# A change to a kernel

A Trainium2 kernel in raw Bass. Each change is traced through the code before it is run; then its result is given, and at the end why.

## The inputs

From the reference program:

~~~python
D_MODEL = 1024
BATCH = 1
SEQ = 1024
DEPTH = 1
DEC_BATCH = 8
DEC_SEQ = 1
PAST_LEN = 2048
PAGE_SIZE = 128
HEAD_DIM = 64
N_Q_HEADS = 8
N_KV_HEADS = 2
GQA_GROUP = N_Q_HEADS // N_KV_HEADS
WINDOW = 128
ROT_DIM = HEAD_DIM // 4
ROPE_THETA = 500000.0
N_HGRN_HEADS = 8
HGRN_DK = 64
HGRN_DV = 64
HGRN_CHUNK = 64
D_ATTN = N_Q_HEADS * HEAD_DIM
D_KV = N_KV_HEADS * HEAD_DIM
D_HGRN_K = N_HGRN_HEADS * HGRN_DK
D_HGRN = N_HGRN_HEADS * HGRN_DV
D_MIX = D_ATTN + D_HGRN
IN_SPLITS = (D_ATTN, D_KV, D_KV, D_HGRN_K, D_HGRN_K, D_HGRN, D_HGRN)
IN_COLS = sum(IN_SPLITS)
D_FF = 2816
EPS = 1e-6
NEG_INF = -1e30
kernel_name = "hymba_swa_sink_hgrn2_macaron_step"
_drawn_inputs = setup_inputs
def setup_inputs(seed: int = 0) -> dict:
    key = jax.random.key(seed)
    ks = jax.random.split(key, 24)
    f32 = jnp.float32
    def w(k, shape, fan_in):
        return jax.random.normal(k, shape, f32) * fan_in ** -0.5
    def gain(k, shape):
        return 1.0 + 0.05 * jax.random.normal(k, shape, f32)
    win_keep = min(WINDOW, PAST_LEN)
    return {
        "x_prompt": jax.random.normal(ks[0], (BATCH, SEQ, D_MODEL), f32),
        "x_sample": jax.random.normal(ks[1], (DEC_BATCH, DEC_SEQ, D_MODEL), f32),
        "cache_win_k": jax.random.normal(ks[2], (DEPTH, DEC_BATCH, win_keep, N_KV_HEADS, HEAD_DIM), f32),
        "cache_win_v": jax.random.normal(ks[3], (DEPTH, DEC_BATCH, win_keep, N_KV_HEADS, HEAD_DIM), f32),
        "state_hgrn": 0.3 * jax.random.normal(ks[4], (DEPTH, DEC_BATCH, N_HGRN_HEADS, HGRN_DK, HGRN_DV), f32),
        "ffn1_pre_g": gain(ks[5], (DEPTH, D_MODEL)),
        "ffn1_post_g": gain(ks[6], (DEPTH, D_MODEL)),
        "ffn1_w_gu": w(ks[7], (DEPTH, D_MODEL, 2 * D_FF), D_MODEL),
        "ffn1_w_down": w(ks[8], (DEPTH, D_FF, D_MODEL), D_FF),
        "mix_pre_g": gain(ks[9], (DEPTH, D_MODEL)),
        "mix_post_g": gain(ks[10], (DEPTH, D_MODEL)),
        "w_in": w(ks[11], (DEPTH, D_MODEL, IN_COLS), D_MODEL),
        "attn_sinks": 0.5 * jax.random.normal(ks[12], (DEPTH, N_Q_HEADS), f32),
        "hgrn_lb": 0.1 * jax.random.normal(ks[13], (DEPTH + 1, D_HGRN_K), f32),
        "hgrn_out_g": gain(ks[14], (DEPTH, HGRN_DV)),
        "w_out": w(ks[15], (DEPTH, D_MIX, D_MODEL), D_MIX),
        "ffn2_pre_g": gain(ks[16], (DEPTH, D_MODEL)),
        "ffn2_post_g": gain(ks[17], (DEPTH, D_MODEL)),
        "ffn2_w_gu": w(ks[18], (DEPTH, D_MODEL, 2 * D_FF), D_MODEL),
        "ffn2_w_down": w(ks[19], (DEPTH, D_FF, D_MODEL), D_FF),
    }
def setup_inputs(seed=0):
    import zlib
    import numpy as np
    out = dict(_drawn_inputs(seed))
    spreads = {}
    factors = {'attn_sinks': 8.0, 'ffn2_post_g': 3.614}
    for name, (base, spread) in spreads.items():
        noise = np.random.default_rng([zlib.crc32(name.encode()), seed]).standard_normal(out[name].shape)
        drawn = base * np.exp(spread * noise) if base else spread * noise
        out[name] = __import__('jax').numpy.asarray(drawn.astype(out[name].dtype))
    for name, factor in factors.items():
        out[name] = (out[name] * factor).astype(out[name].dtype)
    return out
~~~

## The kernel

This version passes the check below. Parts that the changes do not touch are left out, as marked.

~~~python
from contextlib import ExitStack
import numpy as np
import concourse.bass as bass
from concourse import mybir
F32 = mybir.dt.float32
F32R = mybir.dt.float32r
U32 = mybir.dt.uint32
BF16 = mybir.dt.bfloat16
ALU = mybir.AluOpType
ACT = mybir.ActivationFunctionType
AX_X = mybir.AxisListType.X
P = 128
D_MODEL, D_FF = 1024, 2816
N_PROMPT, N_SAMPLE, PAST_LEN = 1024, 8, 2048
TOK = N_PROMPT + N_SAMPLE
NG = 3
GW = TOK // NG
KT = D_MODEL // P
HT = D_FF // P
HEAD, N_HEADS, N_KV, GQA = 64, 8, 2, 4
WINDOW, ROT, THETA = 128, 16, 500000.0
EPS, NEG = 1e-6, -2.0 ** 100
CH = 128
N_CH = N_PROMPT // CH
TPH = 4
POOL_TILES = 3
IN_TILES = 22
F_MIN = 2.0 ** -32
LEVELS = (8, 16, 32, 64)
SUB = 8
FFN_STEPS = HT // 2
FFN_GRANULES, FFN_UNITS = 6, 4 * NG + NG * KT
G_IN = FFN_STEPS * FFN_GRANULES
G_OUT = G_IN + IN_TILES
OUT_TILES = NG * KT
G_FFN2 = G_OUT + OUT_TILES
U_IN = FFN_STEPS * FFN_UNITS
U_OUT = U_IN + NG * IN_TILES
U_FFN2 = U_OUT + NG * KT
UNIT_CREDIT, EVAC_CREDIT, READY_CREDIT = FFN_UNITS, NG, 3
T_K, T_V, T_Q, T_F, T_G = 0, 1, 2, 6, 18
# ... lines 42 to 44 left out
BODIES, BODY_UNITS = 8, 5
V_GAIN = {"ffn1_pre": 0, "ffn1_post": 8, "mix_pre": 16, "mix_post": 24, "ffn2_pre": 32, "ffn2_post": 40}
V_LB0, V_LB1, V_OUTG, V_SINK, V_SINKP, NV = 48, 52, 56, 57, 65, 66
M_LVL, M_SUB, NM = 0, 512, 640
# ... lines 49 to 61 left out
def build(nc, ins, outs):
    ctx = ExitStack()
    with ctx:
# ... lines 65 to 70 left out
        def put(name, shape, dt, offset=None):
            size = (2 if dt == BF16 else 4) * int(np.prod(shape[1:]))
            if offset is None:
                offset = at[0]
                at[0] += (size + 31) // 32 * 32
            assert offset + size <= end, (name, offset + size - end)
            return nc.alloc_sbuf_tensor_at(name, shape, dt, offset=offset)
# ... lines 78 to 80 left out
        ident = put("ident", [P, P], F32)
        ones = put("ones", [P, P], F32)
# ... lines 83 to 86 left out
        w_hi = [put(f"w_hi{s}", [P, 1024], F32R) for s in range(2)]
        w_lo = [put(f"w_lo{s}", [P, 1024], F32R) for s in range(2)]
        x_at = at[0]
        x_hi = put("x_hi", [P, NG, KT, GW], F32R)
        x_lo = put("x_lo", [P, NG, KT, GW], F32R)
        x_end = zone = at[0]
        y = put("y", [P, NG, KT, GW], F32)
        resid = put("resid", [P, NG, KT, GW], F32)
        h_at = at[0]
        h = put("h", [P, NG, 4, GW], F32R)
        sq_bufs = [put("sq_a", [P, KT, GW], F32), put("sq_b", [P, KT, GW], F32, h_at + 4 * GW * 4)]
# ... lines 98 to 104 left out
        rms_y = put("rms_y", [P, 2, GW], F32, silu_at + (NG + 1) * GW * 4)
        at[0] = zone
        sm = put("sm", [P, 2, GQA * 2 * CH], F32)
# ... lines 108 to 112 left out
        band_b = put("band_b", [P, 2 * CH], BF16)
        A = put("A", [P, N_HEADS, CH], F32)
# ... lines 115 to 121 stand in the diff
        state = put("state", [P, TPH, HEAD], F32)
        g_end = put("g_end", [P, TPH], F32)
        mx = put("mx", [P, 2, GQA], F32)
        nm = put("nm", [P, 2, GQA], F32)
        es = put("es", [P, 2, GQA], F32)
        rsum = put("rsum", [P, 2, GQA], F32)
        rden = put("rden", [P, 2, GQA], F32)
        f_s = put("f_s", [P, TPH, N_SAMPLE], F32)
        kg_s = put("kg_s", [P, TPH, N_SAMPLE], F32)
        hi_s = put("hi_s", [P, TPH, N_SAMPLE], F32)
        v_s = put("v_s", [P, N_SAMPLE], F32)
        Q = put("Q", [P, TPH, TOK], F32)
        HQ = put("HQ", [P, TPH, TOK], F32)
        fk_at = at[0]
        FK = put("FK", [P, 5, TOK], F32)
        KR = put("KR", [P, TOK], F32)
        F, KG, HI, v_raw, HG = (FK[:, 0], FK[:, 3]), (FK[:, 1], FK[:, 4]), FK[:, 2], FK[:, 4], FK[:, 0:4]
# ... lines 139 to 147 left out
        x2_hi, x2_lo = x_at + 4 * 2 * KT * GW, x_at + 4 * (NG + 2) * KT * GW
        state_s = put("state_s", [P, TPH, N_SAMPLE, HEAD], F32, x2_hi)
        k_win_s = put("k_win_s", [P, N_SAMPLE, WINDOW], F32, x2_lo)
        v_win_s = put("v_win_s", [P, N_SAMPLE, P], F32, x2_lo + 4096)
        kv_s = put("kv_s", [P, TPH, N_SAMPLE, HEAD], F32, fk_at + 4 * 4 * TOK)
        s_at = [zone + 4 * (NG + 1) * KT * GW]
        def scratch(name, shape):
            buf = put(name, shape, F32, s_at[0])
            s_at[0] += 4 * int(np.prod(shape[1:]))
# ... lines 157 to 168 stand in the diff
        raw_full = [sem(f"raw_full{s}") for s in range(3)]
# ... lines 170 to 182 stand in the diff
        resid_full = [sem(f"resid_full{g}") for g in range(NG)]
# ... lines 184 to 195 stand in the diff
        def _(sp):
            sp.dma_start(resid[:, 0], ins["x"][0]).then_inc(resid_full[0], 16)
            sp.dma_start(vecs[:], ins["vecs"]).then_inc(S["consts_in"], 16)
            sp.dma_start(ident[:], ins["ident"]).then_inc(S["consts_in"], 16)
# ... lines 200 to 240 left out
            def load_out(k, after=2):
                sp.wait_ge(S["w_ready"], G_OUT + k + after)
                sp.dma_start((o_raw if k % 3 == 2 and k < 2 * KT else raw[k % 3])[:], ins["w_out"][k % KT]).then_inc(raw_full[k % 3], 16)
# ... lines 244 to 250 stand in the diff
            sp.dma_start(o_raw[:], ins["w_out"][2]).then_inc(raw_full[2], 16)
            sp.wait_ge(S["st_done"], BODIES)
# ... lines 253 to 297 left out
        def _(pe):
            pe.sem_inc(S["unit_done"], UNIT_CREDIT)
# ... lines 300 to 426 left out
            def body(i):
# ... lines 428 to 479 left out
                def scores(h):
                    for j in range(2):
                        for n in range(2):
                            mm = nc.tensor.matmul(PS[:, 4 + n, j * w:(j + 1) * w], Q[half(n), 2 * h + j, c * CH:(c + 1) * CH],
# ... lines 484 to 498 stand in the diff
                    if h == 0:
# ... lines 500 to 503 left out
                    for a in range(na):
                        for n in range(2):
                            mm = nc.tensor.matmul(PS[half(n), 6, h * 2 * CH:(h + 1) * 2 * CH], v_tok[:, k0 + a, half(n)], pv[:, n, a],
# ... lines 507 to 576 left out
            def out_units(k0, k1):
                for k in range(k0, k1):
                    g = k // KT
                    pe.wait_ge(S["w_ready"], READY_CREDIT + G_OUT + k + 1)
                    if k % KT == 0:
                        pe.wait_ge(S["cat_lo_a"], g + 1)
                        pe.wait_ge(S["cat_lo_h"], g + 1)
                    if k == 0:
                        pe.wait_ge(S["unit_evac"], EVAC_CREDIT + U_OUT)
                    hi, lo = (o_hi, o_lo) if k % 3 == 2 and k < 2 * KT else (w_hi[k % 3], w_lo[k % 3])
                    unit(k % 3, U_OUT + k, [((hi[:, j * P:(j + 1) * P], lo[:, j * P:(j + 1) * P]),
                                             (x_hi[:, g, j, :], x_lo[:, g, j, :])) for j in range(KT)])
# ... lines 589 to 595 stand in the diff
                                              start=True, stop=True)
                mm.then_inc(S["s_scored"], 1)
            def sample_outputs():
                pe.wait_ge(S["qf_done"], 1)
                pe.wait_ge(S["smp_in"], 48)
                nc.tensor.matmul(PS[:, 7, 0:TPH * N_SAMPLE], head_ones[:], qk_s[:].rearrange("p t b -> p (t b)"), start=True, stop=True)
                for t in range(TPH):
                    for b in range(N_SAMPLE):
                        for o in range(2):
                            at_ = t * N_SAMPLE + b
                            mm = nc.tensor.matmul(PS[half(o), 6, at_:at_ + 1], state_s[half(o), t, b, :], qf[half(o), t, b:b + 1],
                                                  start=True, stop=True)
                mm.then_inc(S["s_o_done"], 1)
# ... lines 609 to 615 stand in the diff
                                              hv_s[0:N_SAMPLE, :].rearrange("b (t o v) -> b o t v", o=2, v=HEAD)[:, o],
                                              start=True, stop=True)
                mm.then_inc(S["kvp_done"], 1)
            def sample_attend():
                pe.wait_ge(S["pTs_done"], 1)
                pe.wait_ge(S["vrow_in"], 16)
                for b in range(N_SAMPLE):
                    for n in range(2):
                        at_ = n * N_SAMPLE + b
# ... lines 625 to 632 left out
            for j in range(TPH):
                tr = nc.tensor.transpose(PS[0:N_SAMPLE, 5, j * P:(j + 1) * P], hi_s[:, j, :], ident[:])
            tr.then_inc(S["s_turned"], 1)
            out_units(1, 2)
# ... lines 637 to 677 stand in the diff
        @block.gpsimd
        def _(pool):
            nc.gpsimd.memset(ones[:], 1.0).then_inc(S["ones_done"], 1)
# ... lines 681 to 692 left out
                def fold(g):
                    n = ("S", b + 1, g)
                    q = sq_bufs[sq_no[n]]
                    pool.wait_ge(S["sq_done"], norm_no[n] + 1)
                    nc.gpsimd.tensor_tensor(q[:, 0:KT // 2], q[:, 0:KT // 2], q[:, KT // 2:], ALU.add).then_inc(S["sq_folded"], 1)
# ... lines 698 to 738 left out
                nc.gpsimd.tensor_tensor(dd[:, 6], dd[:, 6], batch(KG[t % 2], b), ALU.mult).then_inc(S["kd_done"], 1)
# ... lines 740 to 742 left out
            for i in range(BODIES):
                body(i)
            def low_attention(g):
# ... lines 746 to 761 stand in the diff
            nc.gpsimd.tensor_tensor(state_s[:].rearrange("p t b v -> p (t b) v"), state_s[:].rearrange("p t b v -> p (t b) v"),
                                    f_s[:].rearrange("p t b -> p (t b)").unsqueeze(2).broadcast_to([P, TPH * N_SAMPLE, HEAD]),
                                    ALU.mult).then_inc(S["sdec_done"], 1)
            pool.wait_ge(S["kv_done"], 1)
# ... lines 766 to 781 stand in the diff
                    gain(o % 3, (30 if o == 2 else 41) + 2 * i + o // 3, V_GAIN["ffn2_pre"])
        @block.scalar
        def _(act):
# ... lines 785 to 809 left out
                def square_y(g):
                    act.wait_ge(S["unit_evac"], EVAC_CREDIT + y_evac[g])
                    square(("F", b, g), y[:, g])
# ... lines 813 to 818 left out
                def square_x(g):
                    square(("S", b + 1, g), resid[:, g])
# ... lines 821 to 957 left out
            def hi_attention(g):
                act.wait_ge(S["attc_done"], BODIES if g else BODIES - 1)
                nc.scalar.activation(x_hi[:, g, 0:TPH], gs(Q, g), ACT.Copy).then_inc(S["cat_hi_a"], 1)
            def hi_hgrn(g):
                act.wait_ge(S["ch_done"], g + 1)
                nc.scalar.activation(x_hi[:, g, TPH:], gs(HQ, g), ACT.Copy).then_inc(S["cat_hi_h"], 1)
            def silu_gates(g):
                nc.scalar.activation(gs(HG, g), gs(HG, g), ACT.Silu).then_inc(S["cg_done"], 1)
            def body(i):
# ... lines 967 to 972 left out
                def exponentials(h):
                    act.wait_ge(S["es_ready"], 2 * i + h + 1)
                    if i:
                        act.wait_ge(S["pt_done"], 2 * i + h - 1)
                    nc.scalar.activation(es[:, h, :], es[:, h, :], ACT.Exp).then_inc(S["es_done"], 1)
                    for q in range(GQA):
# ... lines 979 to 991 stand in the diff
                        act.wait_ge(S["att_done"], 2 * i + h)
                    nc.scalar.activation(pT[:, 0:4 * w].rearrange("p (n c) -> p n c", n=2), PS[:, 4:6, 0:2 * w],
                                         ACT.Copy).then_inc(S["ptc_done"], 1)
# ... lines 995 to 1019 left out
                nc.scalar.activation(g_end[:], gb[:, :, CH - 1], ACT.Exp).then_inc(S["gend_done"], 1)
                exponentials(0)
# ... lines 1022 to 1028 stand in the diff
                    head_log(0, 2, TPH, 6)
                    head_exp(0, 2)
                act.wait_ge(S["kdt_done"], i + 1)
                nc.scalar.activation(kdT[:], PS[:, 7, :], ACT.Copy).then_inc(S["kdtc_done"], 1)
# ... lines 1033 to 1050 stand in the diff
                act.wait_ge(S["o_done"], i + 1)
                nc.scalar.activation(batch(HQ[:, t], b), PS[:, 7, :].rearrange("p (j c) -> p j c", j=TPH),
                                     ACT.Copy).then_inc(S["oc_done"], 1)
# ... lines 1054 to 1059 left out
            ST = slice(N_PROMPT, TOK)
            def out_split(k):
                dst, src = (o_hi, o_raw) if k % 3 == 2 and k < 2 * KT else (w_hi[k % 3], raw[k % 3])
                use = (33, 33, 22)[k % 3] + k // 3
                act.wait_ge(raw_full[k % 3], 16 * use + 16)
                act.wait_ge(S["unit_done"], UNIT_CREDIT + U_OUT + k - 2)
                nc.scalar.activation(dst[:], src[:], ACT.Copy).then_inc(S["w_hi_done"], 1)
# ... lines 1067 to 1078 stand in the diff
            out_split(2)
            head_squares(1)
            act.wait_ge(S["s_turned"], 1)
# ... lines 1082 to 1085 left out
            hi_attention(1)
            act.wait_ge(S["css_done"], 3)
# ... lines 1088 to 1095 stand in the diff
            head_squares(2)
            act.wait_ge(S["s_max"], 1)
            nc.scalar.activation(st_s[0:64, 3:4], st_s[0:64, 3:4], ACT.Exp).then_inc(S["s_exp"], 1)
# ... lines 1099 to 1106 left out
            nc.scalar.activation(pT_s[:], PS[:, 3, 0:64], ACT.Copy).then_inc(S["pTs_done"], 1)
            out_split(10)
# ... lines 1109 to 1148 stand in the diff
        @block.vector
        def _(dve):
            seq = Seq(dve, S["dve_seq"])
            dve.sem_inc(S["unit_evac"], EVAC_CREDIT)
            dve.sem_inc(S["w_ready"], READY_CREDIT)
# ... lines 1154 to 1158 left out
            def split_lo(n, s):
                dve.wait_ge(S["w_hi_done"], n + 1)
                nc.vector.tensor_tensor(w_lo[s][:], raw[s][:], w_hi[s][:].bitcast(F32), ALU.subtract)\
                    .then_inc(S["w_ready"], 1)
            def fold(n):
                q = sq_bufs[sq_no[n]]
                dve.wait_ge(S["sq_done"], norm_no[n] + 1)
                nc.vector.tensor_tensor(q[:, 0:KT // 2], q[:, 0:KT // 2], q[:, KT // 2:], ALU.add).then_inc(S["y_folded"], 1)
# ... lines 1167 to 1169 left out
                nc.vector.tensor_tensor(y[:, g], y[:, g], rb, ALU.mult).then_inc(S["y_scaled"], 1)
# ... lines 1171 to 1207 left out
                            nc.vector.tensor_tensor(silu_g[:, g], PS[:, v % 3, :GW], rms[:, g], ALU.mult).then_inc(S["unit_evac"], 1)
# ... lines 1209 to 1211 left out
                            nc.vector.tensor_tensor(prod[:, g], PS[:, v % 3, :GW], rms[:, g], ALU.mult).then_inc(S["unit_evac"], 1)
# ... lines 1213 to 1258 left out
                        nc.vector.tensor_tensor(y[:, g, m, :], y[:, g, m, :], PS[:, d % 3, :GW], ALU.add).then_inc(S["unit_evac"], 1)
# ... lines 1260 to 1384 left out
            def head_scaled(g):
                dve.wait_ge(S["crms_done"], g + 1)
                nc.vector.tensor_tensor(gs(HQ, g), gs(HQ, g), c_root[:], ALU.mult).then_inc(S["co_done"], 1)
            def head_gated(g):
                dve.wait_ge(S["co_done"], g + 1)
                dve.wait_ge(S["cg_done"], g + 1)
                nc.vector.scalar_tensor_tensor(gs(HQ, g), gs(HQ, g), vecs[:, V_OUTG:V_OUTG + 1], gs(HG, g),
                                               ALU.mult, ALU.mult).then_inc(S["ch_done"], 1)
            def low_hgrn(g):
                dve.wait_ge(S["cat_hi_h"], g + 1)
                nc.vector.tensor_tensor(x_lo[:, g, TPH:], gs(HQ, g), x_hi[:, g, TPH:].bitcast(F32),
                                        ALU.subtract).then_inc(S["cat_lo_h"], 1)
            def body(i):
# ... lines 1398 to 1440 left out
                def sub_max(h):
# ... lines 1442 to 1446 left out
                    seq(nc.vector.scalar_tensor_tensor(per(mx), per(mx), HEAD ** -0.5, sinks, ALU.mult, ALU.max))
                    seq(nc.vector.tensor_scalar(nm[:, h, :], mx[:, h, :], -1.0, None, ALU.mult))
                    nc.vector.tensor_tensor(per(es), sinks, per(mx), ALU.subtract).then_inc(S["es_ready"], 1)
# ... lines 1450 to 1456 stand in the diff
                    if i:
                        dve.wait_ge(S["o_done"], i)
                    dve.wait_ge(S["gend_done"], i + 1)
# ... lines 1460 to 1502 left out
                over(1)
# ... lines 1504 to 1514 stand in the diff
                    level(i + 1, 2)
# ... lines 1516 to 1520 left out
            ST = slice(N_PROMPT, TOK)
            def out_split(k):
                hi, lo, src = (o_hi, o_lo, o_raw) if k % 3 == 2 and k < 2 * KT else (w_hi[k % 3], w_lo[k % 3], raw[k % 3])
                dve.wait_ge(S["w_hi_done"], G_OUT + k + 1)
                nc.vector.tensor_tensor(lo[:], src[:], hi[:].bitcast(F32), ALU.subtract).then_inc(S["w_ready"], 1)
            def out_evac(k):
                dve.wait_ge(S["unit_done"], UNIT_CREDIT + U_OUT + k + 1)
                nc.vector.tensor_copy(y[:, k // KT, k % KT, :], PS[:, k % 3, :GW]).then_inc(S["unit_evac"], 1)
            def scaled(g):
                dve.wait_ge(S["rms_done"], norm_no[("F", 1, g)] + 1)
                rb = rms_y[:, g % 2, :].unsqueeze(1).broadcast_to([P, KT, GW])
                nc.vector.tensor_tensor(y[:, g], y[:, g], rb, ALU.mult).then_inc(S["y_scaled"], 1)
            def added(g):
                dve.wait_ge(S["y_scaled"], NG + g + 1)
                dve.wait_ge(resid_full[g], 32)
                for m in range(KT):
                    st = nc.vector.scalar_tensor_tensor(resid[:, g, m, :], y[:, g, m, :], GAIN_F[1][:, m:m + 1],
# ... lines 1538 to 1547 stand in the diff
            nc.vector.tensor_tensor(qk_s[:], HQ[:, :, ST], kg_s[:], ALU.mult).then_inc(S["qf_done"], 1)
            dve.wait_ge(S["att_done"], 2 * BODIES)
            dve.wait_ge(S["win_out"], 32)
            nc.vector.tensor_copy(pick[0:N_SAMPLE], ident[0:N_SAMPLE, 0:N_SAMPLE].unsqueeze(2).broadcast_to([N_SAMPLE, N_SAMPLE, HEAD]))\
# ... lines 1552 to 1643 stand in the diff
    s, t = np.arange(CH)[:, None], np.arange(CH)[None]
    mixc = np.zeros((P, NM), np.float32)
    for i, b in enumerate(LEVELS):
# ... lines 1647 to 1666 left out
def kernel(**inputs):
# ... lines 1668 to 1671 left out
    arrays = {"x": c(x.reshape(NG, GW, KT, P).transpose(0, 3, 2, 1))}
# ... lines 1673 to 1683 left out
    q, k, v, hq, hf, hi, hg = np.split(w_in, np.cumsum([512, 128, 128, 512, 512, 512])[:6], axis=1)
# ... lines 1685 to 1687 left out
    arrays["w_in"] = c(w_in.reshape(KT, P, IN_TILES, P).transpose(2, 1, 0, 3)).reshape(IN_TILES, P, KT * P)
    w_out = inputs["w_out"][0]
    w_att = w_out[:512].reshape(N_KV, GQA, HEAD, D_MODEL).transpose(1, 0, 2, 3).reshape(512, D_MODEL)
# ... lines 1691 to 1697 stand in the diff
    arrays.update(tables())
    nc = bacc.Bacc("TRN2", target_bir_lowering=False, num_devices=1)
    ins = {k: nc.dram_tensor("in_" + k, v.shape, F32, kind="ExternalInput").ap() for k, v in arrays.items()}
# ... lines 1701 to 1711 left out
    sp = r["out_state"].reshape(2, HEAD, TPH, HEAD).transpose(2, 0, 1, 3).reshape(1, 1, N_HEADS, HEAD, HEAD)
# ... lines 1713 to 1717 left out
~~~

## The check

Each version is built for the chip and then run in the instruction-level simulator with its race detector on. The run must end, and the outputs must be finite and agree with the reference within bounds. A version can fail by a data race, a semaphore race, a deadlock, NaN or inf, wrong values, a read of memory that it has not written, or a refusal by the build. The simulator fills memory that was never written with NaN and refuses most reads of bytes that still belong to an earlier tile.

## Change 1, to the kernel above

~~~diff
--- before.py
+++ after.py
@@ -115,7 +115,6 @@
         v_at = at[0]
         V = put("V", [P, N_CH, P], F32)
         kdT = put("kdT", [P, TPH * CH], F32)
-        diag = put("diag", [P, GQA, CH], F32)
         v_tok = put("v_tok", [P, N_CH, P], F32)
         St = put("St", [P, 2 * TPH, HEAD], F32)
         state_at = at[0]
@@ -157,12 +156,12 @@
             assert s_at[0] <= state_at
             return buf
         hv_s = scratch("hv_s", [P, N_HEADS * HEAD])
-        pick = scratch("pick", [P, N_SAMPLE, HEAD])
         v_row = scratch("v_row", [P, P])
         sT = scratch("sT", [P, 2 * N_SAMPLE * GQA])
         pT_s = scratch("pT_s", [P, 2 * N_SAMPLE * GQA])
         p_s = scratch("p_s", [P, WINDOW])
         st_s = scratch("st_s", [P, 6])
+        pick = put("pick", [P, N_SAMPLE, HEAD], F32, zone + 4 * KT * GW)
         qf = put("qf", [P, TPH, N_SAMPLE], F32, x2_hi + 8192)
         qk_s = put("qk_s", [P, TPH, N_SAMPLE], F32, x2_hi + 8192 + 128)
         PS = ctx.enter_context(nc.psum_tensor("PS", [P, 8, 512], F32))
@@ -170,13 +169,13 @@
         for n in ("consts_in w_gained w_hi_done w_ready unit_done unit_evac x_split_lo x_split_hi x_new y_scaled "
                   "sq_done ss_done sq_folded y_folded root_done rms_done spilled gain_done ones_done y_zero silu_done "
                   "h_ready mixc_in rope_in smp_in out_in win_out sig_done fmax_done ln_done rot_done rot_read roped vtp_done "
-                  "vtok_done scan_done vt_done vc_done gend_done a_done kd_done diag_done "
+                  "vtok_done scan_done vt_done vc_done gend_done a_done kd_done divided "
                   "band_done dif0 dif1 dif2 dif3 dif4 dif5 dec0 dec1 dec2 dec3 dec4 dec5 dec6 dec7 qk0 qk1 qk2 qk3 qk4 qk7 "
                   "lvl0 lvl1 lvl2 lvl3 lvl4 "
                   "kdt_done kdtc_done o_done oc_done s_done st_done mem_zero sc_done es_ready es_done "
                   "exp_done rd_done pt_done ptc_done att_done attc_done csq_done css_done croot_done "
                   "crms_done co_done cg_done ch_done cat_hi_a cat_hi_h cat_lo_a cat_lo_h x_split_lo_late "
-                  "s_turned vrow_done hv_done vrow_in qf_done pick_done kcol_done s_scored s_o_done sT_done hqs_done sT_turned s_max s_exp "
+                  "s_turned vrow_done hv_done vrow_in qf_done pick_done kcol_done y2_sq y2_folded y2_scaled x2_half x2_hi x2_low s_scored s_o_done sT_done hqs_done sT_turned s_max s_exp "
                   "s_prob sP_turned pTs_done s_att_done s_attc_done kvp_done kv_done sdec_done snew_done half_in "
                   "h_hi_done h_lo_done dve_seq cleared").split():
             sem(n)
@@ -184,12 +183,12 @@
         S = sems
         norms = [("S", 0, g) for g in range(NG)]
         norms += [("F", 0, g) for g in range(NG)] + [("S", 1, g) for g in range(NG)]
-        norms += [("F", 1, 0), ("F", 1, 1), ("S", 2, 0), ("S", 2, 1), ("F", 1, 2), ("S", 2, 2)]
+        norms += [("F", 1, 0), ("S", 2, 0), ("F", 1, 1), ("S", 2, 1), ("F", 1, 2), ("S", 2, 2)]
         norms += [("F", 2, g) for g in range(NG)]
         norm_no = {n: i for i, n in enumerate(norms)}
         sq_no = {n: 1 if n in (("F", 0, 2), ("S", 0, 1), ("S", 1, 1), ("S", 2, 0), ("S", 2, 1), ("S", 2, 2), ("F", 2, 2)) else 0 for n in norms}
         fold_no = {n: k for k, n in enumerate(n for n in norms if n[0] == "S")}
-        y_fold_no = {n: k for k, n in enumerate(n for n in norms if n[0] == "F" and (n[1] == 1 or n[2] == 0))}
+        y_fold_no = {n: k for k, n in enumerate(n for n in norms if n[0] == "F" and (n[2] == 0 or n == ("F", 1, 1)))}
         GAIN_F = {0: half_gain[:, 0, :], 1: vecs[:, V_GAIN["mix_post"]:V_GAIN["mix_post"] + 8], 2: half_gain[:, 1, :]}
         block = ctx.enter_context(nc.Block())
         @block.sync
@@ -244,7 +243,7 @@
             load_out(3, 1)
             sp.wait_ge(S["unit_done"], UNIT_CREDIT + U_OUT)
             sp.dma_start(state_s[:], ins["state"]).then_inc(S["smp_in"], 16)
-            sp.dma_start(k_win_s[:, :, 0:WINDOW - 1], ins["k_cache"]).then_inc(S["smp_in"], 16)
+            sp.dma_start(k_win_s[:], ins["k_cache"]).then_inc(S["smp_in"], 16)
             sp.dma_start(v_win_s[0:WINDOW - 1], ins["v_cache"]).then_inc(S["smp_in"], 16)
             load_out(4, 1)
             sp.wait_ge(S["o_done"], BODIES)
@@ -484,15 +483,14 @@
                                                   KR[half(n), k0 * CH:(c + 1) * CH], start=False, stop=True, skip_group_check=True)
                     mm.then_inc(S["sc_done"], 1)
                 def probs_by_key(h):
-                    pe.wait_ge(S["diag_done"], 2 * i + h + 1)
+                    pe.wait_ge(S["divided"], 2 * i + h + 1)
                     pe.wait_ge(S["exp_done"], 2 * i + 2)
                     if h:
                         pe.wait_ge(S["ptc_done"], 2 * i + 1)
                     for q in range(GQA):
                         for a in range(na):
                             at_ = (q % 2) * w + a * CH
-                            mm = nc.tensor.matmul(PS[:, 4 + q // 2, at_:at_ + CH], sm[:, h, q * w + a * CH:q * w + (a + 1) * CH],
-                                                  diag[:, q, :], start=True, stop=True)
+                            mm = nc.tensor.transpose(PS[:, 4 + q // 2, at_:at_ + CH], sm[:, h, q * w + a * CH:q * w + (a + 1) * CH], ident[:])
                     mm.then_inc(S["pt_done"], 1)
                 def attend(h):
                     pe.wait_ge(S["ptc_done"], 2 * i + h + 1)
@@ -589,7 +587,6 @@
             half = lambda o: slice(HEAD * o, HEAD * (o + 1))
             def sample_scores():
                 pe.wait_ge(S["kcol_done"], 1)
-                pe.wait_ge(S["croot_done"], 3)
                 for b in range(N_SAMPLE):
                     for n in range(2):
                         mm = nc.tensor.matmul(PS[:, 4 + n, b * GQA:(b + 1) * GQA], k_win_s[half(n), b, :], Q[half(n), :, N_PROMPT + b],
@@ -609,7 +606,6 @@
             def sample_values():
                 pe.wait_ge(S["hv_done"], 1)
                 pe.wait_ge(S["pick_done"], 1)
-                pe.wait_ge(S["croot_done"], 4)
                 for b in range(N_SAMPLE):
                     for o in range(2):
                         mm = nc.tensor.matmul(PS[half(o), 4 + b // 2, 256 * (b % 2):256 * (b % 2) + 256], pick[0:N_SAMPLE, b, :],
@@ -637,41 +633,70 @@
             pe.wait_ge(S["vrow_done"], 1)
             pe.wait_ge(S["hv_done"], 1)
             head_sums(1, 0, TPH, 4)
-            out_units(2, 5)
+            out_units(2, 3)
+            pe.wait_ge(S["croot_done"], 3)
+            sample_values()
+            out_units(3, 4)
+            pe.wait_ge(S["kv_done"], 1)
+            sample_outputs()
             sample_scores()
-            sample_outputs()
-            out_units(5, 6)
+            out_units(4, 5)
             pe.wait_ge(S["sT_done"], 1)
             nc.tensor.transpose(PS[0:W, 4, 0:WINDOW], sT[:], ident[:])\
                 .then_inc(S["sT_turned"], 1)
-            out_units(6, 7)
+            out_units(5, 6)
             pe.wait_ge(S["hqs_done"], 1)
             pe.wait_ge(S["s_exp"], 2)
             head_sums(2, 0, TPH, 4)
-            out_units(7, 8)
+            out_units(6, 7)
             pe.wait_ge(S["s_prob"], 1)
             nc.tensor.transpose(PS[:, 3, 0:W], p_s[0:W, :], ident[0:W, 0:W]).then_inc(S["sP_turned"], 1)
-            out_units(8, 9)
+            out_units(7, 8)
             sample_attend()
-            sample_values()
-            out_units(9, 14)
-            pe.wait_ge(S["kv_done"], 1)
+            out_units(8, 12)
+            pe.wait_ge(S["s_attc_done"], 1)
             norm_sum(("F", 1, 0))
-            out_units(14, 18)
+            out_units(12, 17)
+            norm_sum(("S", 2, 0))
+            out_units(17, 18)
             norm_sum(("F", 1, 1))
-            out_units(18, 20)
-            norm_sum(("S", 2, 0))
-            out_units(20, OUT_TILES)
+            out_units(18, 23)
             norm_sum(("S", 2, 1))
-            def x_ready(g):
-                pe.wait_ge(S["x_split_lo"], NG * 2 + g + 1)
-                pe.wait_ge(S["x_split_lo_late"], NG * 2 + g + 1)
-            def by_then(g):
+            out_units(23, OUT_TILES)
+            def last_sum(part):
+                i = norm_no[("F", 1, 2)]
+                pe.wait_ge(S["y2_folded"], part + 1)
+                if part == 0:
+                    pe.wait_ge(S["root_done"], i - 1)
+                for m in range(2):
+                    mm = nc.tensor.matmul(PS[:, 3 + i % 2, :GW], ones[:], sq_bufs[sq_no[("F", 1, 2)]][:, KT // 2 * part + m, :],
+                                          start=(part == 0 and m == 0), stop=(part == 1 and m == 1))
+                if part:
+                    mm.then_inc(S["ss_done"], 1)
+            def pair_unit(g, o, halves=False):
                 if g == 0:
-                    norm_sum(("F", 1, 2))
-                elif g == 2:
-                    norm_sum(("S", 2, 2))
-            pair_by_group(G_FFN2, U_FFN2, x_ready, by_then)
+                    pe.wait_ge(S["w_ready"], READY_CREDIT + G_FFN2 + o + 1)
+                bank = (2 * g + o) % 3
+                pe.wait_ge(S["unit_evac"], U_FFN2 + 2 * g + o + 1)
+                for k in range(KT):
+                    if halves and k % (KT // 2) == 0:
+                        pe.wait_ge(S["x2_low"], 2 * k // KT + 1)
+                    wh, wl, vh, vl = w_hi[o][:, k * P:(k + 1) * P], w_lo[o][:, k * P:(k + 1) * P], x_hi[:, g, k, :], x_lo[:, g, k, :]
+                    nc.tensor.matmul(PS[:, bank, :GW], wh, vh, start=(k == 0), stop=False)
+                    nc.tensor.matmul(PS[:, bank, :GW], wh, vl, start=False, stop=False)
+                    mm = nc.tensor.matmul(PS[:, bank, :GW], wl, vh, start=False, stop=(k == KT - 1))
+                mm.then_inc(S["unit_done"], 1)
+            last_sum(0)
+            pe.wait_ge(S["x_split_lo_late"], NG * 2 + 1)
+            pair_unit(0, 0)
+            last_sum(1)
+            pair_unit(0, 1)
+            pe.wait_ge(S["x_split_lo_late"], NG * 2 + 2)
+            pair_unit(1, 0)
+            pair_unit(1, 1)
+            pair_unit(2, 0, halves=True)
+            norm_sum(("S", 2, 2))
+            pair_unit(2, 1)
             ffn(G_FFN2, U_FFN2, 1, 2)
             for g in range(1, NG):
                 norm_sum(("F", 2, g))
@@ -746,16 +771,6 @@
                 pool.wait_ge(S["cat_hi_a"], g + 1)
                 nc.gpsimd.tensor_tensor(x_lo[:, g, 0:TPH], Q[:, :, g * GW:(g + 1) * GW],
                                         x_hi[:, g, 0:TPH].bitcast(F32), ALU.subtract).then_inc(S["cat_lo_a"], 1)
-            def border_low(g):
-                pool.wait_ge(S["x_split_hi"], NG * 2 + g + 1)
-                t = slice(0, POOL_TILES)
-                nc.gpsimd.tensor_tensor(x_lo[:, g, t], resid[:, g, t], x_hi[:, g, t].bitcast(F32), ALU.subtract)\
-                    .then_inc(S["x_split_lo"], 1)
-            def border_fold(g):
-                n = ("S", 2, g)
-                q = sq_bufs[sq_no[n]]
-                pool.wait_ge(S["sq_done"], norm_no[n] + 1)
-                nc.gpsimd.tensor_tensor(q[:, 0:KT // 2], q[:, 0:KT // 2], q[:, KT // 2:], ALU.add).then_inc(S["sq_folded"], 1)
             low_attention(0)
             low_attention(1)
             pool.wait_ge(S["s_o_done"], 1)
@@ -766,16 +781,11 @@
             pool.wait_ge(S["sdec_done"], 1)
             nc.gpsimd.tensor_tensor(state_s[:], state_s[:], kv_s[:], ALU.add).then_inc(S["snew_done"], 1)
             low_attention(2)
-            border_low(0)
-            border_fold(0)
             gain(0, 41, V_GAIN["ffn2_pre"])
-            border_low(1)
             gain(1, 41, V_GAIN["ffn2_pre"])
-            border_fold(1)
             gain(2, 30, V_GAIN["ffn2_pre"])
             gain(0, 42, V_GAIN["ffn2_pre"])
-            border_low(2)
-            border_fold(2)
+            pool.wait_ge(S["x_new"], 2 * NG)
             nc.gpsimd.memset(y[:], 0.0).then_inc(S["y_zero"], 1)
             with pool.Fori(1, FFN_STEPS) as i:
                 for o in range(4):
@@ -979,13 +989,12 @@
                         last = nc.scalar.activation(sm[:, h, q * w:(q + 1) * w], PS[:, 4 + q // 2, (q % 2) * w:(q % 2 + 1) * w], ACT.Exp,
                                                     bias=nm[:, h, q:q + 1], scale=HEAD ** -0.5, accum_out=rsum[:, h, q:q + 1])
                     last.then_inc(S["exp_done"], 1)
-                def reciprocals(h):
+                def divide(h):
                     act.wait_ge(S["rd_done"], 2 * i + h + 1)
-                    if 2 * i + h:
-                        act.wait_ge(S["pt_done"], 2 * i + h)
                     for q in range(GQA):
-                        last = nc.scalar.activation(diag[:, q, :], ident[:], ACT.Copy, scale=rden[:, h, q:q + 1])
-                    last.then_inc(S["diag_done"], 1)
+                        part = sm[:, h, q * w:(q + 1) * w]
+                        last = nc.scalar.activation(part, part, ACT.Copy, scale=rden[:, h, q:q + 1])
+                    last.then_inc(S["divided"], 1)
                 def probs(h):
                     act.wait_ge(S["pt_done"], 2 * i + h + 1)
                     if 2 * i + h:
@@ -1022,7 +1031,7 @@
                 unit_end(0)
                 if b and t < TPH - 1:
                     logs(t + 1)
-                reciprocals(0)
+                divide(0)
                 unit_end(1)
                 if i == BODIES - 1:
                     act.wait_ge(S["css_done"], 2)
@@ -1033,18 +1042,19 @@
                 exponentials(1)
                 unit_end(2)
                 if i == BODIES - 1:
-                    act.wait_ge(S["unit_done"], UNIT_CREDIT + U_OUT - 2)
-                    hi_attention(0)
+                    act.wait_ge(S["unit_evac"], EVAC_CREDIT + U_OUT - 2)
+                    silu_gates(0)
                 probs(0)
                 if i < BODIES - 1:
                     first_decays(i + 1)
-                reciprocals(1)
+                divide(1)
                 if i < BODIES - 1:
                     decay(i + 1, 1)
+                if i == BODIES - 1:
+                    hi_attention(0)
                 unit_end(3)
                 if i == BODIES - 1:
-                    act.wait_ge(S["unit_evac"], EVAC_CREDIT + U_OUT)
-                    silu_gates(0)
+                    hi_hgrn(0)
                 probs(1)
                 if i < BODIES - 1:
                     decay(i + 1, 2)
@@ -1067,12 +1077,19 @@
             def square_y(g):
                 act.wait_ge(S["unit_evac"], EVAC_CREDIT + U_OUT + KT * (g + 1))
                 square(("F", 1, g), y[:, g])
+            half_of = lambda a: slice(KT // 2 * a, KT // 2 * (a + 1))
+            def square_last(a):
+                n = ("F", 1, 2)
+                act.wait_ge(S["unit_evac"], EVAC_CREDIT + U_OUT + 2 * KT + KT // 2 * (a + 1))
+                act.wait_ge(S["ss_done"], norm_no[("F", 1, 1)] + 1)
+                nc.scalar.activation(sq_bufs[sq_no[n]][:, half_of(a)], y[:, 2, half_of(a)], ACT.Square, scale=D_MODEL ** -0.5)\
+                    .then_inc(S["sq_done" if a else "y2_sq"], 1)
             def border_hi(g):
                 act.wait_ge(S["x_new"], NG + g + 1)
                 nc.scalar.activation(x_hi[:, g], resid[:, g], ACT.Copy).then_inc(S["x_split_hi"], 1)
             def square_x(g):
                 square(("S", 2, g), resid[:, g])
-            hi_hgrn(0)
+            act.wait_ge(S["unit_evac"], EVAC_CREDIT + U_OUT)
             silu_gates(1)
             silu_gates(2)
             act.preload_act_table_set("natural_log_exp_and_others")
@@ -1088,8 +1105,8 @@
             head_log(1, 0, TPH, 4)
             head_exp(1, 3)
             out_split(4)
+            out_split(5)
             hi_hgrn(1)
-            out_split(5)
             out_split(6)
             out_split(7)
             act.wait_ge(S["hqs_done"], 1)
@@ -1109,40 +1126,46 @@
             act.wait_ge(S["s_att_done"], 1)
             nc.scalar.activation(Q[:, :, ST], PS[:, 3, 0:TPH * N_SAMPLE].rearrange("p (t b) -> p t b", t=TPH),
                                  ACT.Copy).then_inc(S["s_attc_done"], 1)
-            out_split(11)
-            out_split(12)
             act.wait_ge(S["out_in"], 64)
             act.wait_ge(S["s_attc_done"], 1)
             hi_attention(2)
-            out_split(13)
+            out_split(11)
             hi_hgrn(2)
-            out_split(14)
+            out_split(12)
             act.wait_ge(S["cat_lo_h"], NG)
             square_y(0)
+            out_split(13)
+            out_split(14)
+            inverse(("F", 1, 0))
             out_split(15)
             out_split(16)
-            inverse(("F", 1, 0))
+            border_hi(0)
             out_split(17)
+            square_x(0)
             out_split(18)
             square_y(1)
             out_split(19)
-            border_hi(0)
+            inverse(("S", 2, 0))
             out_split(20)
-            square_x(0)
             inverse(("F", 1, 1))
             out_split(21)
+            square_last(0)
             out_split(22)
-            inverse(("S", 2, 0))
+            border_hi(1)
             out_split(23)
-            border_hi(1)
+            square_x(1)
             split_hi(0, 67, 41, U_OUT + 22)
-            square_x(1)
             split_hi(1, 68, 41, U_OUT + 23)
-            square_y(2)
             inverse(("S", 2, 1))
+            square_last(1)
             split_hi(2, 69, 30, U_OUT + 24)
             inverse(("F", 1, 2))
-            border_hi(2)
+            for a in range(2):
+                if a:
+                    act.wait_ge(S["x_new"], 2 * NG)
+                else:
+                    act.wait_ge(S["x2_half"], 1)
+                nc.scalar.activation(x_hi[:, 2, half_of(a)], resid[:, 2, half_of(a)], ACT.Copy).then_inc(S["x2_hi"], 1)
             square_x(2)
             inverse(("S", 2, 2))
             ffn(U_FFN2, 1, [41, 41, 30], 66, 2, lambda: None)
@@ -1450,7 +1473,7 @@
                 def over(h):
                     dve.wait_ge(S["exp_done"], 2 * i + h + 1)
                     if i:
-                        dve.wait_ge(S["diag_done"], 2 * i + h - 1)
+                        dve.wait_ge(S["divided"], 2 * i + h - 1)
                     seq(nc.vector.tensor_tensor(rsum[:, h, :], rsum[:, h, :], es[:, h, :], ALU.add))
                     nc.vector.reciprocal(rden[:, h, :], rsum[:, h, :]).then_inc(S["rd_done"], 1)
                 def states():
@@ -1504,11 +1527,11 @@
                 weights_low(2)
                 if not after:
                     head_scaled(0)
+                    head_gated(0)
                 unit_end(3)
                 states()
                 if not after:
                     weights_low(3)
-                    head_gated(0)
                     return
                 if after:
                     decayed(i + 1, 0)
@@ -1538,10 +1561,41 @@
                                                         resid[:, g, m, :], ALU.mult, ALU.add)
                 st.then_inc(S["x_new"], 1)
             def border_low(g):
-                t = slice(POOL_TILES, KT)
                 dve.wait_ge(S["x_split_hi"], NG * 2 + g + 1)
-                nc.vector.tensor_tensor(x_lo[:, g, t], resid[:, g, t], x_hi[:, g, t].bitcast(F32), ALU.subtract)\
+                nc.vector.tensor_tensor(x_lo[:, g], resid[:, g], x_hi[:, g].bitcast(F32), ALU.subtract)\
                     .then_inc(S["x_split_lo_late"], 1)
+            def border_fold(g):
+                n = ("S", 2, g)
+                q = sq_bufs[sq_no[n]]
+                dve.wait_ge(S["sq_done"], norm_no[n] + 1)
+                nc.vector.tensor_tensor(q[:, 0:KT // 2], q[:, 0:KT // 2], q[:, KT // 2:], ALU.add).then_inc(S["sq_folded"], 1)
+            half_of = lambda a: slice(KT // 2 * a, KT // 2 * (a + 1))
+            def last_fold(a):
+                q = sq_bufs[sq_no[("F", 1, 2)]]
+                if a:
+                    dve.wait_ge(S["sq_done"], norm_no[("F", 1, 2)] + 1)
+                else:
+                    dve.wait_ge(S["y2_sq"], 1)
+                lo, hi = KT // 2 * a, KT // 2 * a + 2
+                nc.vector.tensor_tensor(q[:, lo:hi], q[:, lo:hi], q[:, hi:hi + 2], ALU.add).then_inc(S["y2_folded"], 1)
+            def last_new(a):
+                t = half_of(a)
+                dve.wait_ge(S["rms_done"], norm_no[("F", 1, 2)] + 1)
+                rb = rms_y[:, 0, :].unsqueeze(1).broadcast_to([P, KT // 2, GW])
+                nc.vector.tensor_tensor(y[:, 2, t], y[:, 2, t], rb, ALU.mult).then_inc(S["y_scaled" if a else "y2_scaled"], 1)
+                if a:
+                    dve.wait_ge(S["y_scaled"], 2 * NG)
+                else:
+                    dve.wait_ge(S["y2_scaled"], 1)
+                dve.wait_ge(resid_full[2], 32)
+                for m in range(t.start, t.stop):
+                    st = nc.vector.scalar_tensor_tensor(resid[:, 2, m, :], y[:, 2, m, :], GAIN_F[1][:, m:m + 1],
+                                                        resid[:, 2, m, :], ALU.mult, ALU.add)
+                st.then_inc(S["x_new" if a else "x2_half"], 1)
+            def last_low(a):
+                t = half_of(a)
+                dve.wait_ge(S["x2_hi"], a + 1)
+                nc.vector.tensor_tensor(x_lo[:, 2, t], resid[:, 2, t], x_hi[:, 2, t].bitcast(F32), ALU.subtract).then_inc(S["x2_low"], 1)
             low_hgrn(0)
             out_split(2)
             nc.vector.tensor_tensor(qf[:], HQ[:, :, ST], f_s[:], ALU.mult)
@@ -1552,92 +1606,103 @@
                 .then_inc(S["pick_done"], 1)
             out_evac(0)
             out_split(3)
-            head_scaled(1)
             out_evac(1)
             out_split(4)
+            head_scaled(1)
+            out_evac(2)
+            dve.wait_ge(S["smp_in"], 48)
+            nc.vector.tensor_copy(k_win_s[:, :, WINDOW - 1], KR[:, ST]).then_inc(S["kcol_done"], 1)
+            out_split(5)
             head_gated(1)
-            out_evac(2)
-            out_split(5)
-            low_hgrn(1)
+            dve.wait_ge(S["kvp_done"], 1)
+            dve.wait_ge(S["kcol_done"], 1)
+            for t in range(TPH):
+                src = PS[:, 4:8, :].rearrange("p a (b t v) -> p t (a b) v", b=2, t=TPH)[:, t]
+                kvp = nc.vector.tensor_tensor(kv_s[:, t], src, kg_s[:, t, :].unsqueeze(2).broadcast_to([P, N_SAMPLE, HEAD]), ALU.mult)
+            kvp.then_inc(S["kv_done"], 1)
             out_evac(3)
             out_split(6)
-            dve.wait_ge(S["smp_in"], 48)
-            nc.vector.tensor_copy(k_win_s[:, :, WINDOW - 1], KR[:, ST]).then_inc(S["kcol_done"], 1)
-            out_evac(4)
-            out_split(7)
+            low_hgrn(1)
+            dve.wait_ge(S["s_o_done"], 1)
+            small = lambda bank: PS[:, bank, 0:TPH * N_SAMPLE].rearrange("p (t b) -> p t b", t=TPH)
+            seq(nc.vector.tensor_tensor(qk_s[:], hi_s[:], small(7), ALU.mult))
+            nc.vector.tensor_tensor(HQ[:, :, ST], qk_s[:], small(6), ALU.add).then_inc(S["hqs_done"], 1)
             dve.wait_ge(S["s_scored"], 1)
             for n in range(2):
                 turn = nc.vector.tensor_copy(sT[:, 32 * n:32 * n + 32], PS[:, 4 + n, 0:32])
             turn.then_inc(S["sT_done"], 1)
-            dve.wait_ge(S["s_o_done"], 1)
-            small = lambda bank: PS[:, bank, 0:TPH * N_SAMPLE].rearrange("p (t b) -> p t b", t=TPH)
-            seq(nc.vector.tensor_tensor(qk_s[:], hi_s[:], small(7), ALU.mult))
-            nc.vector.tensor_tensor(HQ[:, :, ST], qk_s[:], small(6), ALU.add).then_inc(S["hqs_done"], 1)
-            out_evac(5)
+            out_evac(4)
+            out_split(7)
             dve.wait_ge(S["sT_turned"], 1)
             sink = vecs[0:64, V_SINKP:V_SINKP + 1]
             seq(nc.vector.tensor_reduce(st_s[0:64, 0:1], PS[0:64, 4, 0:WINDOW], AX_X, ALU.max))
             seq(nc.vector.scalar_tensor_tensor(st_s[0:64, 1:2], st_s[0:64, 0:1], HEAD ** -0.5, sink, ALU.mult, ALU.max))
             seq(nc.vector.tensor_scalar(st_s[0:64, 2:3], st_s[0:64, 1:2], -1.0, None, ALU.mult))
             nc.vector.tensor_tensor(st_s[0:64, 3:4], sink, st_s[0:64, 1:2], ALU.subtract).then_inc(S["s_max"], 1)
+            out_evac(5)
             out_split(8)
-            out_evac(6)
             dve.wait_ge(S["s_exp"], 2)
             seq(nc.vector.tensor_tensor(st_s[0:64, 4:5], st_s[0:64, 4:5], st_s[0:64, 3:4], ALU.add))
             seq(nc.vector.reciprocal(st_s[0:64, 5:6], st_s[0:64, 4:5]))
             nc.vector.tensor_scalar(p_s[0:64], p_s[0:64], st_s[0:64, 5:6], None, ALU.mult).then_inc(S["s_prob"], 1)
+            out_evac(6)
             out_split(9)
+            head_scaled(2)
             out_evac(7)
-            head_scaled(2)
             out_split(10)
+            head_gated(2)
             out_evac(8)
-            head_gated(2)
             out_split(11)
-            dve.wait_ge(S["kvp_done"], 1)
-            for t in range(TPH):
-                src = PS[:, 4:8, :].rearrange("p a (b t v) -> p t (a b) v", b=2, t=TPH)[:, t]
-                kvp = nc.vector.tensor_tensor(kv_s[:, t], src, kg_s[:, t, :].unsqueeze(2).broadcast_to([P, N_SAMPLE, HEAD]), ALU.mult)
-            kvp.then_inc(S["kv_done"], 1)
             out_evac(9)
+            low_hgrn(2)
             out_split(12)
             out_evac(10)
             out_split(13)
+            fold(("F", 1, 0))
             out_evac(11)
             out_split(14)
-            low_hgrn(2)
             out_evac(12)
+            scaled(0)
             out_split(15)
-            fold(("F", 1, 0))
             out_evac(13)
+            added(0)
             out_split(16)
             out_evac(14)
             out_split(17)
-            scaled(0)
+            border_low(0)
             out_evac(15)
             out_split(18)
-            added(0)
+            border_fold(0)
             out_evac(16)
             out_split(19)
             fold(("F", 1, 1))
             out_evac(17)
             out_split(20)
-            border_low(0)
             out_evac(18)
+            scaled(1)
             out_split(21)
-            scaled(1)
             out_evac(19)
+            added(1)
             out_split(22)
-            added(1)
             out_evac(20)
+            last_fold(0)
             out_split(23)
             out_evac(21)
             border_low(1)
+            split_lo(G_FFN2, 0)
             out_evac(22)
-            split_lo(G_FFN2, 0)
+            border_fold(1)
+            split_lo(G_FFN2 + 1, 1)
             out_evac(23)
-            split_lo(G_FFN2 + 1, 1)
-            fold(("F", 1, 2))
-            ffn(G_FFN2, U_FFN2, 1, 2, lambda: None, {(0, 1): lambda: scaled(2), (1, 0): lambda: added(2), (1, 1): lambda: border_low(2)})
+            last_fold(1)
+            def last_halves():
+                last_new(0)
+                last_new(1)
+            def last_lows():
+                last_low(0)
+                last_low(1)
+                border_fold(2)
+            ffn(G_FFN2, U_FFN2, 1, 2, lambda: None, {(0, 0): last_halves, (0, 1): last_lows})
 def tables():
     ident = np.eye(P, dtype=np.float32)
     head_ones = np.kron(np.eye(2), np.ones((HEAD, HEAD))).astype(np.float32)
@@ -1691,7 +1756,8 @@
     w_out = np.concatenate([w_att, w_out[512:]], axis=0)
     arrays["w_out"] = c(w_out.reshape(KT, P, KT, P).transpose(2, 1, 0, 3)).reshape(KT, P, KT * P)
     kc, vc = inputs["cache_win_k"][0], inputs["cache_win_v"][0]
-    arrays["k_cache"] = c(kc[:, 1:].reshape(N_SAMPLE, WINDOW - 1, P).transpose(2, 0, 1))
+    arrays["k_cache"] = np.zeros((P, N_SAMPLE, WINDOW), np.float32)
+    arrays["k_cache"][:, :, :WINDOW - 1] = kc[:, 1:].reshape(N_SAMPLE, WINDOW - 1, P).transpose(2, 0, 1)
     arrays["v_cache"] = c(vc[:, 1:].reshape(N_SAMPLE, WINDOW - 1, P).transpose(1, 0, 2))
     arrays["state"] = c(inputs["state_hgrn"][0].reshape(N_SAMPLE, TPH, 2, HEAD, HEAD)
                         .transpose(2, 3, 1, 0, 4)).reshape(P, TPH, N_SAMPLE, HEAD)
~~~

### Trace

1. Hunks in order.
 - `diag` (2048 B) is dropped. `pick` (2048 B) moves from scratch to `zone + 4*KT*GW`.
 - Semaphores: `diag_done` becomes `divided`. Added: `y2_sq y2_folded y2_scaled x2_half x2_hi x2_low`.
 - `norms` reorders S20 before F11, and `y_fold_no` drops F12.
 - SP loads all 128 columns of `k_win_s`.
 - PE: `probs_by_key` becomes transposes on banks 4 and 5, two `croot_done` waits move, and the w_out phase is reordered with `last_sum` and `pair_unit`.
 - Pool: `border_low` and `border_fold` leave, and the `y` memset waits on `x_new`.
 - ACT: `divide` scales `sm` in place; `silu_gates(0)`, `hi_attention(0)` and `hi_hgrn(0)` move; group 2 is handled in halves.
 - DVE: the sample work and borders are reordered, and `last_*` helpers are added.
 - Host: `k_cache` is padded with zeros.

2. `divide` in place. ACT writes `sm[:,h]`, then `exp_done`. DVE waits for it, computes `rden`, then `rd_done`. ACT waits `2*i+h+1`, so its own earlier write is ordered through a semaphore. PE waits `divided` 2i+h+1 and `exp_done` 2i+2. At i=0, h=0 that is 1 and 2. At i=7, h=1 it is 16 and 16. Does the next exponential overwrite `sm` early? `act.wait_ge(S["pt_done"], 2 * i + h - 1)` covers the transposes of body i-1. `rden[h]` was last read by divide number 2(i-1)+h+1 = 2i+h-1, which `over` waits for. Closed.

3. Transposes. `sm`, `ident` and PSUM are all F32, and the blocks are 128x128. An fp32 transpose of a finite probability is what the old product with diag gave. Bank 4/5 reuse for h=1 waits `ptc_done` 2i+1. Legal and ordered.

4. `pick`. GW=344, so 4*KT*GW = 11008, and `pick` covers zone+11008..13056. That is `y[:,1,0]` and part of `y[:,1,1]`. The first `y` write there is `out_evac(8)`. DVE waits `kvp_done` before `out_evac(3)`, so PE has finished reading. `sm` ends at zone+8192. What lies at 11008 in the mixing layout is partly in left-out lines. DVE writes `pick` after `att_done` 16 and `win_out` 32. Scratch loses 2048 B and `state_at` falls 2048 B, so the assertion balances.

5. `k_win_s`. The DMA now covers column 127, which DVE also writes. DVE first waits `smp_in` 48, which is all three full counts, so the DMA has landed. `kv_s` covers bytes 0..8192 from FK[:,4]. KR[:,1024] starts at byte 4128+4096 = 8224, beyond it. The `win_out` wait stands earlier in the DVE stream. Clear.

6. Banks 4-7 for the samples.
 - `croot_done` 3 was the old guard before banks 4 and 5 after `head_sums(1, ...)`, and 4 was the guard after `head_sums(2, ...)`. `sample_values` now stands between those two, so 3 fits.
 - `kv_done` precedes `sample_outputs` (banks 6, 7) and `sample_scores` (4, 5).
 - `sT_done` precedes the bank 4 transpose.
 - `hqs_done` and `s_exp` 2 precede `head_sums(2)`.
 - Bank 3 is copied by ACT before `s_attc_done`, which PE awaits before `norm_sum(("F", 1, 0))`. That norm is 9, on bank 4; norm 10 uses bank 3.
 No collision seen.

7. Cycles among the early w_out units. ACT `out_split(5)` needs units 0..2, and PE runs unit 2 before `sample_values`. `out_split(6)` needs unit 3, which stands before the `kv_done` wait. DVE reaches `kvp_done` after `out_split(5)`. `out_split(7)` needs unit 4, which runs after scores that need only `kcol_done`, already done. DVE `s_o_done` follows `out_split(6)`. `s_max` comes from DVE after `sT_turned`, and unit 5 precedes PE's `s_exp` wait, so `out_split(8)` (units 0..5) is possible on either side of the exponentials. `out_split(9)` needs unit 6, now after `s_exp` 2. ACT's place for it is in left-out lines; DVE takes it after `s_exp`. `out_split(10)` needs unit 7, before `sample_attend`. No printed cycle.

8. ACT now waits `out_in` 64 before `out_split(11)`, formerly after `out_split(12)`. Could SP be behind a `load_out(k)` needing split 11? `load_out(14)` waits `w_ready` G_OUT+15, which with the credit of 3 means splits 0..11. The `out_in` transfers and their place among the loads are in left-out lines. Likewise the reload of `resid[:,1]`, whose bytes hold scratch: `kvp_done` now precedes the last `pT_s` read. The Trainium skill does not say anything on these; both remain open risks.

9. Body 7. `silu_gates(0)` waits evacuations up to U_OUT-2. Tile 21, group 0 is unit 63 of 66, so its evacuation makes U_IN+64 = U_OUT-2. Evacuation implies the matmul ended, so `hi_attention(0)` and `hi_hgrn(0)` may overwrite `x_hi[:,0]` without the removed `unit_done` wait. DVE `head_gated(0)` comes before `unit_end(3)`; it needs unit 63 evacuated earlier, and the last two units may follow. The inside of `unit_end` is left out.

10. Norm numbers: F10=9, S20=10, F11=11, S21=12, F12=13, S22=14. ACT squares and inverts in this order. PE sums it too: F10, S20, F11, S21, `last_sum`, S22. `square_last(0)` before `square_x(1)` increments `y2_sq`, not `sq_done`, so counts hold. It waits `ss_done` 12, which frees `sq_a`.

11. `last_sum`. `last_fold(0)` makes q[0:2] += q[2:4], and `last_fold(1)` makes q[4:6] += q[6:8]. PE reads 0,1 then 4,5, so all eight tiles are included. The group on bank 4 stays open across `pair_unit(0, 0)`, which uses bank 0. The Trainium skill's PSUM page says `first_mm` clears only its own bank, so the partial sum survives. `root_done` 12 means norm 11 on bank 4 was consumed.

12. `pair_unit`. Unit n waits `unit_evac` U_FFN2+n+1. With credit 3, n=0 needs none new, n=3 needs unit 0, n=5 needs unit 2. Banks are 0,1,2,0,1,2. `w_ready` is tested for both weights at g=0. Can `last_halves` block? It needs `rms_done` of F12, from `last_sum(1)`, which needs `y2_folded` 2, issued before DVE's `ffn`, and unit 0 needs no new evacuation. `last_lows` needs ACT's `x2_hi` and `sq_done` 15, and neither needs a later unit. S22's sum follows unit 4, which needs unit 1 evacuated and `x2_low` 2 from `last_lows`. A DVE wait on silu after unit 1 can therefore be met.

13. Group 2 counts. `y_scaled` reaches 6 and `x_new` reaches 6, in `last_new(1)`. `x2_low` 1 and 2 gate k=0 and k=4. Pool's memset waits `x_new` 6, after every read of `y`. `x_split_lo_late` 7 and 8 come from `border_low`, which now covers all eight tiles, replacing Pool's three. `sq_folded` passes from Pool to DVE after PE consumed the first six.

14. Weighing. No fault follows from the printed lines. The riskiest printed access is the open F12 accumulation together with half-wise `x_hi`/`x_lo`; it is closed by `pe.wait_ge(S["x2_low"], 2 * k // KT + 1)` and the separate bank. The remaining doubt is SP's unseen order against the earlier `out_in` wait (deadlock) and the scratch reload (race). The forecast is a pass.

Verdict before the run: it passes the check (chance of passing: 68 in 100).

### Result

The version passed the check.

## Why change 1 passed

A near version deadlocked:

~~~text
DeadlockException: Deadlock detected!
simulate(): machine quiescent with 6 timeline(s) still parked — deadlock:
  Core 0: DVE waits for an instruction of its own.
  The program has branches, so an instruction said to be still to come may never run.
  Core 0: DVE is stuck at I-10872 (EventSemaphore, just before kernel.py:1198): y_scaled (Sem112) is 6 and must be >= 7. DVE I-10882 (TensorTensor, kernel.py:1193) would add 1, but comes 9 instructions after this wait, on the same engine; 1 more instruction would add to it.
[cut]
~~~

From that version to this one:

~~~diff
--- before.py
+++ after.py
@@ -1583,6 +1583,9 @@
                 dve.wait_ge(S["rms_done"], norm_no[("F", 1, 2)] + 1)
                 rb = rms_y[:, 0, :].unsqueeze(1).broadcast_to([P, KT // 2, GW])
-                nc.vector.tensor_tensor(y[:, 2, t], y[:, 2, t], rb, ALU.mult).then_inc(S["y2_scaled"], 1)
-                dve.wait_ge(S["y2_scaled"], a + 1)
+                nc.vector.tensor_tensor(y[:, 2, t], y[:, 2, t], rb, ALU.mult).then_inc(S["y_scaled" if a else "y2_scaled"], 1)
+                if a:
+                    dve.wait_ge(S["y_scaled"], 2 * NG)
+                else:
+                    dve.wait_ge(S["y2_scaled"], 1)
                 dve.wait_ge(resid_full[2], 32)
                 for m in range(t.start, t.stop):
~~~

The delicate place is the count of `y_scaled`. `last_new` replaces one `scaled(2)` by two half multiplies, and later waits in the second FFN still count one increment per group. The line that keeps this right is `.then_inc(S["y_scaled" if a else "y2_scaled"], 1)`: the first half counts on its own semaphore and the second stands for the whole group. The total before the second FFN's own scalings (`last_new` itself runs inside DVE's second `ffn` call) is 3 (first FFN) + 2 (`scaled(0)`, `scaled(1)`) + 1 = 6, as `dve.wait_ge(S["y_scaled"], 2 * NG)` requires.

In the near version both halves incremented `y2_scaled`, so that total was 5. The message fits: the first scaling of the second FFN likely made it 6, the wait asks for 7, and DVE I-10882, the next increment, comes 9 instructions later on the same engine. One more would follow it, which makes three groups. The rule comes from code and message: an in-order engine cannot pass a wait that only its own later instruction satisfies.

The other new orders hold too. `last_sum` keeps its group open on bank 4 while `pair_unit(0, 0)` uses bank 0, and `x2_low` gates each half of group 2. The FFN lines holding the wait for 7 are left out.

The trace in hindsight. The forecast was right. Step 13 decides it: "`y_scaled` reaches 6 and `x_new` reaches 6, in `last_new(1)`" recounts as 3 + 2 + 1. It does not follow the total into the second FFN's waits, and step 14 ranks the bank 4 group and the `x2_low` halves as riskiest instead.

Step 1 is false in "two `croot_done` waits move": the wait for 3 moves ahead of `sample_values`, the wait for 4 is deleted.

Steps 4, 7, 8 and 9 rested partly on left-out lines. For the simulator the pass settles step 8's doubts, the `out_in` wait before `out_split(11)` and the reload of `resid[:,1]`, and the unseen overlap of `pick` in step 4. The chip was not run.

To carry over. When one counted step is split into halves, recount every semaphore the old step incremented, through to its later absolute waits in following phases, and check that exactly one half, the second, which stands for the whole, still carries the old increment wherever those waits still count it.
